# A change to a kernel

A Trainium2 kernel in Tile for eight cores. Each change is traced through the code before it is run; then its result is given, and at the end why.

## The inputs

From the reference program:

~~~python
D_MODEL = 1024
BATCH = 1
SEQ = 1024
DEPTH = 2
GRID_W = 64
CTX_LEN = 256
N_MIXERS = 2
HEAD_DIM = 64
NORM_EPS = 1e-6
ATTN_SCALE = HEAD_DIM ** -0.5
A_HEADS = 16
A_KV_HEADS = 4
A_GROUP = A_HEADS // A_KV_HEADS
A_WIDTH = A_HEADS * HEAD_DIM
A_KV_WIDTH = A_KV_HEADS * HEAD_DIM
A_IN = 2 * A_WIDTH + 2 * A_KV_WIDTH
ROPE_THETA = 10000.0
ROPE_AXIS_DIM = HEAD_DIM // 2
ROPE_HALF = ROPE_AXIS_DIM // 2
Q_BLOCK = 128
B_HEADS = 16
B_WIDTH = B_HEADS * HEAD_DIM
B_IN = 4 * B_WIDTH
WIN_R = 8
WIN_C = 16
N_A_LAYERS = (DEPTH + N_MIXERS - 1) // N_MIXERS
N_B_LAYERS = DEPTH // N_MIXERS
kernel_name = "hybrid_gqa_natten_prefix_dit"
_drawn_inputs = setup_float32
def setup_float32(seed: int = 0) -> dict:
    key = jax.random.key(0)
    ks = jax.random.split(key, 20)
    f32 = jnp.float32
    d = D_MODEL
    nrm = lambda k, shp, s: (jax.random.normal(k, shp, f32) * s)
    return {
        "x": nrm(ks[0], (BATCH, SEQ, d), 1.0),
        "c": nrm(ks[1], (BATCH, d), 1.0),
        "ctx": nrm(ks[2], (BATCH, CTX_LEN, d), 1.0),
        "c_ctx": nrm(ks[3], (d,), 1.0),
        "norm_g": 1.0 + nrm(ks[4], (DEPTH, d), 0.02),
        "w_mod": nrm(ks[5], (DEPTH, d, 3 * d), 0.5 * d ** -0.5),
        "b_mod": nrm(ks[6], (DEPTH, 3 * d), 0.01),
        "a_w_in": nrm(ks[7], (N_A_LAYERS, d, A_IN), d ** -0.5),
        "a_q_norm_g": 1.0 + nrm(ks[8], (N_A_LAYERS, HEAD_DIM), 0.02),
        "a_k_norm_g": 1.0 + nrm(ks[9], (N_A_LAYERS, HEAD_DIM), 0.02),
        "a_w_out": nrm(ks[10], (N_A_LAYERS, A_WIDTH, d), A_WIDTH ** -0.5),
        "b_w_in": nrm(ks[11], (N_B_LAYERS, d, B_IN), d ** -0.5),
        "b_rpb": nrm(ks[12], (N_B_LAYERS, B_HEADS, 2 * WIN_R - 1, 2 * WIN_C - 1), 0.02),
        "b_w_out": nrm(ks[13], (N_B_LAYERS, B_WIDTH, d), B_WIDTH ** -0.5),
        "final_norm_g": 1.0 + nrm(ks[14], (d,), 0.02),
    }
def setup_float32(seed=0):
    import zlib
    import numpy as np
    out = dict(_drawn_inputs(seed))
    spreads = {}
    factors = {'ctx': 3.171,
     'norm_g': 8.0,
     'b_mod': 8.0,
     'a_q_norm_g': 8.0,
     'a_k_norm_g': 8.0,
     'b_rpb': 59.029,
     'final_norm_g': 8.337}
    for name, (base, spread) in spreads.items():
        noise = np.random.default_rng([zlib.crc32(name.encode()), seed]).standard_normal(out[name].shape)
        drawn = base * np.exp(spread * noise) if base else spread * noise
        out[name] = __import__('jax').numpy.asarray(drawn.astype(out[name].dtype))
    for name, factor in factors.items():
        out[name] = (out[name] * factor).astype(out[name].dtype)
    return out
def setup_inputs():
    return {k: jnp.asarray(v).astype(jnp.bfloat16) for k, v in setup_float32(0).items()}
~~~

## The kernel

This version passes the check below. Parts that the changes do not touch are left out, as marked.

~~~python
import numpy as np
import ml_dtypes
from concourse import bass, mybir
F32 = mybir.dt.float32
F32R = mybir.dt.float32r
F16 = mybir.dt.float16
BF = mybir.dt.bfloat16
ACT = mybir.ActivationFunctionType
ALU = mybir.AluOpType
AX = mybir.AxisListType
G8 = [list(range(8))]
NEG = -30000.0
# ... lines 13 to 19 stand in the diff
        "b_rpb": (None, CORES, None, None),
    }
def _tables():
    p = np.arange(128)
# ... lines 24 to 30 stand in the diff
    tab = np.zeros((8, 128, 2, 160), np.float32)
    for r in range(8):
        tab[r, :, 0, :128] = cos[:, 128 * r:128 * r + 128]
        tab[r, :, 0, 128:] = 1.0
# ... lines 35 to 41 stand in the diff
    ms = np.where(ok, 0.0, NEG)
    mt = ms.T
    ch = np.zeros((128, 832), np.float32)
    ch[:, 0:128] = ident
    ch[:, 128:192] = 1.0
    ch[:, 192:256] = np.concatenate([mt, mt])
    ch[:, 256:320] = np.concatenate([ms, ms])
    j = np.arange(31)[:, None]
    y = np.arange(256)[None]
    ch[0:31, 320:576] = (y - 48 - j) % 64 == 0
    ch[0:31, 576:832] = (78 - y - j) % 64 == 0
    cb = np.zeros((128, 192), np.float32)
    cb[:, 0:128] = ident
# ... lines 55 to 58 left out
    return tab, cf, ch.astype(np.float16), cb.astype(ml_dtypes.bfloat16)
# ... lines 60 to 62 left out
def kernel(tc, ins, outs):
    nc = tc.nc
    out = outs[0]
    V, S, P, T = nc.vector, nc.scalar, nc.gpsimd, nc.tensor
# ... lines 67 to 71 left out
    pid = nc.sync.partition_id()
    with tc.sbuf_pool(name="w", bufs=1) as wp, tc.sbuf_pool(name="k", bufs=1) as kp, \
            tc.sbuf_pool(name="t", bufs=2) as tp, \
            tc.psum_pool(name="pa", bufs=2) as pa, tc.psum_pool(name="pb", bufs=4) as pb:
        def bank(shape, dt=F32, name="bk"):
            return pb.tile(shape, dt, name=name, tag="bk")
        def big(shape, dt=F32, name="bg"):
            return pa.tile(shape, dt, name=name, tag="bg")
        S.preload_act_table_set("natural_log_exp_and_others")
        dma = nc.sync.dma_start
        def after(d, ref):
            tc.add_manual_dep(d.ins, ref.ins.name, mybir.DependencyInfo(
                mybir.DependencyClass.Sync, mybir.DependencyReason.DATA), reason="queue order")
        xci = kp.tile([128, 2, 1024], BF, name="xci", tag="VC")
        xin, cin = xci[:, 0], xci[0:32, 1]
# ... lines 87 to 99 stand in the diff
        wav = ins["a_w_in"][0].rearrange("(k p) c -> p k c", p=128)
        wbv = ins["b_w_in"][0].rearrange("(k p) c -> p k c", p=128)
        dma(out=cb[:], in_=cb_d[:, :])
# ... lines 103 to 109 stand in the diff
        for u, nm in enumerate(("a_q_norm_g", "a_k_norm_g")):
            dma(out=vec2[22 + u:23 + u, :].rearrange("o (v d) -> o v d", v=2),
                in_=ins[nm][:, :].unsqueeze(1).broadcast_to([1, 2, 64]))
        dma(out=rp[:], in_=ins["b_rpb"][0].rearrange("h a b -> (h a) b"))
        dma(out=ch[:], in_=ch_d[:, :])
        dma(out=cf[:], in_=cf_d[:, :])
        dma(out=wa[:, :, 1024:1280], in_=wav[:, :, 1024:1280])
        idb, idf, idh = cb[:, 0:128], cf[:, 0:128], ch[:, 0:128]
        ones64 = ch[:, 128:192]
        onr = kp.tile([128, 128], F32R, name="onr")
        blr = kp.tile([128, 128], F32R, name="blr")
        one_f = tp.tile([128, 128], F32, name="one_f", tag="lnv")
        V.memset(one_f[:], 1.0)
        V.tensor_copy(onr[:], one_f[:])
        V.tensor_copy(blr[:], cf[:, 128:256])
        epsc = kp.tile([128, 1], F32, name="epsc")
        V.memset(epsc[:], 1e-6)
        c44 = kp.tile([128, 1], F32, name="c44")
        V.memset(c44[:], 44.0)
        vps = bank([128, 16], BF, "vps")
# ... lines 130 to 134 left out
        S.activation(sc[:, 1], sc[:, 0], ACT.Exp, scale=-1.0)
        S.activation(sc[:, 2], sc[:, 1], ACT.Ln, bias=1.0)
        S.activation(sc[:, 1], sc[:, 2], ACT.Exp, scale=-1.0)
# ... lines 138 to 142 left out
        def matvec(l):
            ps = bank([128, 3, 4], name="mps")
# ... lines 145 to 149 left out
        def modloc(l, ps):
            loc = kp.tile([128, 3, 2], F32, name=f"mloc{l}")
            tmp = kp.tile([128, 3, 2], F32, name=f"mtmp{l}")
            V.tensor_copy(tmp[:], ps[:, :, 0:2])
            V.tensor_add(loc[:], tmp[:], ps[:, :, 2:4])
            V.tensor_add(loc[:], loc[:],
                         vt[:, 16 + 3 * l:19 + 3 * l].unsqueeze(2).broadcast_to([128, 3, 2]))
            al = kp.tile([128, 8, 3, 2], F32, name=f"mall{l}")
            return loc, al
        def modsend(cc, recv, loc, al):
            return cc.remote_dma_broadcast_einops(
                al[:].rearrange("p r s v -> p r (s v)"), loc[:].rearrange("p s v -> p (s v)"),
                remote_sem=recv, repeat="R p f -> S p R f")
        def modfin(l, al):
# ... lines 164 to 168 left out
            for v in range(2):
                ref = V.scalar_tensor_tensor(a[:, v], m[:, 8:16, v], 1.0, gn, ALU.add, ALU.mult)
# ... lines 171 to 174 left out
        sq0 = tp.tile([128, 8, 160], F32R, name="sq0", tag="x5")
        xp = bank([128, 8, 128], BF, "xp")
        xc = bank([128, 8, 32], BF, "xc")
        for k in range(8):
            T.transpose(xc[:, k, :], cin[:, 128 * k:128 * k + 128], idb[0:32, 0:32])
        for k in range(8):
            T.transpose(xp[:, k, :], xin[:, 128 * k:128 * k + 128], idb)
        V.tensor_copy(xT[:, :, 128:160], xc[:])
        S.activation(sq0[:, :, 128:160], xc[:], ACT.Square)
        for k in (0, 4):
            V.tensor_copy(xT[:, k:k + 4, 0:128], xp[:, k:k + 4])
            S.activation(sq0[:, k:k + 4, 0:128], xp[:, k:k + 4], ACT.Square)
# ... lines 187 to 189 left out
        def rstd_from(ps, name):
            lnv = tp.tile([128, 160], F32, name="lnv", tag="lnv")
            rb = kp.tile([128, 160], F32, name=name)
            S.activation(lnv[:], ps[:], ACT.Ln, scale=1.0 / 1024, bias=epsc[:])
            S.activation(rb[:], lnv[:], ACT.Exp, scale=-0.5)
            return rb
        vps2 = bank([128, 32], BF, "vps2")
# ... lines 197 to 201 left out
        rps0 = bank([128, 160], name="rps")
        ssq_mm(rps0, sq0, 0, 8)
        warm = bank([128, 512], name="warm")
        for k in range(9):
            T.matmul(warm[:], idb, xin[:, 0:512], start=True, stop=True)
        loc0, al0 = modloc(0, mps0)
        with tc.collective(replica_groups=G8, shared_outs=[al0[:]], sems=1) as cc:
            (recv,) = cc.sems
            inc = modsend(cc, recv, loc0, al0)
            cc.wait_inc(recv, inc, acquire=[al0[:]])
        rb0 = rstd_from(rps0, "rb0")
        h32 = tp.tile([128, 8, 160], F32, name="xn", tag="x5")
        for k in (0, 4):
            V.tensor_mul(h32[:, k:k + 4], xT[:, k:k + 4], rb0[:].unsqueeze(1).broadcast_to([128, 4, 160]))
# ... lines 216 to 223 left out
        for t_, v_ in ((QB, 0.0), (KBC, 1.0), (KB, 1.0)):
            P.memset(t_[64:128], v_)
        wm.append(wp.tile([128, 8, 384], BF, name="wm1", tag="wm"))
        for d in (
                dma(out=tab[:], in_=tab_d[bass.ds(pid, 1)].rearrange("o p a b -> (o p) a b")),
                dma(out=wa[:, :, 1280:1536], in_=wav[:, :, 1280:1536]),
                dma(out=wm[1][:], in_=wmv[1]),
                dma(out=wa[:, :, 0:512], in_=wav[:, :, 0:512]),
                dma(out=wa[:, :, 512:1024], in_=wav[:, :, 512:1024])):
            after(d, mod_ref)
        hhi = kp.tile([128, 8, 160], F16, name="hhi", tag="hhi")
        hlo = kp.tile([128, 8, 160], F16, name="hlo", tag="hlo")
# ... lines 236 to 238 left out
        for k in range(8):
            S.activation(h32[:, k, 0:128], h32[:, k, 0:128], ACT.Identity, scale=a0[:, 0, k:k + 1],
                         bias=sh0[:, 0, k:k + 1])
            if k % 2:
                kk = slice(k - 1, k + 1)
# ... lines 244 to 254 left out
        def qk_proj(cols, n, pool=bank):
            ps = pool([128, n, 160], name="qps")
            for k in range(8):
                for m in range(n):
                    w_ = wa[:, k, cols + 128 * m:cols + 128 * m + 128]
                    T.matmul(ps[:, m, :], w_, hhi[:, k], start=(k == 0 and m == 0), stop=False,
                             skip_group_check=True)
                    T.matmul(ps[:, m, :], w_, hlo[:, k], start=False, stop=(k == 7), skip_group_check=True)
            return ps
        class Tail:
            def __init__(self, ps, n, u):
# ... lines 266 to 268 left out
                self.rs = tp.tile([128, n, 160], F32, name="rs", tag="rs")
            def a(self):
                n, ps = self.n, self.ps
                sq = tp.tile([128, n, 160], F32R, name="qsq", tag="qsq")
# ... lines 273 to 305 left out
        VA = kp.tile([128, 8, 256], F16, name="VA", tag="VA")
        VC = kp.tile([32, 8, 256], F16, name="VC", tag="VC")
# ... lines 308 to 315 left out
        QA = kp.tile([128, 8, 2, 160], F16, name="QA", tag="QA")
# ... lines 317 to 331 left out
        mx = kp.tile([128, 16, 3], F32, name="mx")
# ... lines 333 to 367 left out
        def gated(g, o_, n_, sl_):
            rl = tp.tile([128, 2, n_], F32, name="rl", tag=f"rl{n_}")
# ... lines 370 to 375 left out
        def qab(g):
            return (QA[:, 2 * g:2 * g + 2].rearrange("p a b t -> p (a b) t"),
                    QB[:, 2 * g:2 * g + 2].rearrange("p a b t -> p (a b) t"))
        pts, ols, cqs = {}, {}, {}
        def st_(g, c2):
            qa, qb = qab(g)
            st = big([128, 2, 4, 128], name="st")
# ... lines 383 to 386 left out
            pt = tp.tile([128, 2, 2, 2, 128], F16, name="pt", tag="pt")
            S.activation(pt[:].rearrange("p u a b t -> p (u a b t)"), st[:].rearrange("p u a t -> p (u a t)"),
                         ACT.Exp)
            pts[g, c2] = pt
        def pv_(g, c2):
            if c2 == 0:
                ols[g] = bank([128, 2, 2, 128], name="ol")
            for u in range(2):
                kc = 2 * c2 + u
                for par in range(2):
                    T.matmul(ols[g][:, par], vx(g, kc, par), pts[g, c2][:, u, :, par, :],
                             start=(kc == 0 and par == 0), stop=(kc == 9), skip_group_check=True)
        def cst_(g):
            qa, qb = qab(g)
            cq = bank([128, 384], name="cq") if g < 3 else big([128, 384], name="cq")
# ... lines 402 to 405 left out
            ptc = tp.tile([128, 2, 2, 2, 32], F16, name="ptc", tag="ptc")
            S.activation(ptc[:].rearrange("p u a b t -> p (u a b t)"), cq[:, 0:256], ACT.Exp)
            cqs[g] = (cq, ptc)
        def cpv_(g):
            cq, ptc = cqs[g]
            olc = cq[:, 256:384].rearrange("p (q a t) -> p q a t", q=2, a=2)
            for u in range(2):
                for par in range(2):
                    T.matmul(olc[:, par], vx(g, 8 + u, par), ptc[:, u, :, par, :], start=(u == 0 and par == 0),
                             stop=(u == 1), skip_group_check=True)
        def fin_(g):
            gated(g, ols[g], 128, slice(0, 128))
            gated(g, cqs[g][0][:, 256:384].rearrange("p (q a t) -> p q a t", q=2, a=2), 32, slice(128, 160))
        raw = [kp.tile([128, 64, 30], F16, name=f"raw{d}", tag=f"raw{d}") for d in range(2)]
        rpf = kp.tile([31, 2, 32], F16, name="rpf")
        def bias_raw0():
            rps = bank([31, 2, 32], name="rpps")
# ... lines 423 to 425 left out
        def bias_raw(i):
            d, q4 = i // 4, i % 4
            b0 = 320 + 256 * d
            ps = bank([128, 16, 30], name="bps")
# ... lines 430 to 433 left out
            S.copy(raw[d][:, 16 * q4:16 * q4 + 16], ps[:])
        def bias_tables():
# ... lines 436 to 439 left out
            for d, Be in ((0, BTe), (1, BSe)):
                for h in range(2):
                    for rho in range(2):
                        pr = slice(64 * rho, 64 * rho + 64)
                        st = h * 15 + 1 - rho
                        P.tensor_add(Be[pr, h], raw[d][pr, :, st:st + 14].rearrange("p c f -> p f c"),
                                     ch[pr, 192 + 64 * d:256 + 64 * d].unsqueeze(1).broadcast_to([64, 14, 64]))
            P.tensor_copy(BTi[:], BTe[:, :, 2:12])
            P.memset(BTi[:, :, 0], NEG)
            P.memset(BTi[64:128, :, 1], NEG)
            P.memset(BTi[0:64, :, 9], NEG)
            P.memset(BSi[:, :, 576:832], 0.0)
            BSv = BSi[:, :, 0:576].rearrange("p h (e c) -> p h e c", c=64)
            P.tensor_copy(BSv, BSe[:, :, 2:11])
            P.memset(BSv[0:64, :, 8], NEG)
            P.memset(BSv[64:128, :, 0], NEG)
            return BTe, BTi, BSe, BSi
        sz = kp.tile([128, 8, 160], F16, name="sz", tag="sz")
        def silu_from(dst, ps, n):
            zc = kp.tile([128, n], F32, name="zc", tag="zc")
            ze = tp.tile([128, n], F32, name="ze", tag="ze")
            S.activation(zc[:], ps, ACT.Relu, bias=c44[:])
            S.activation(ze[:], zc[:], ACT.Exp, scale=-1.0, bias=c44[:])
            S.activation(ze[:], ze[:], ACT.Ln, bias=1.0)
            S.activation(ze[:], ze[:], ACT.Exp, scale=-1.0)
            return lambda: V.tensor_mul(dst, ze[:], ps)
        def z_(b):
            n = (3, 3, 2)[b]
            ps = bank([128, n, 160], name="zps")
            for m in range(n):
                for k in range(8):
                    c_ = 1536 + 128 * (3 * b + m)
                    T.matmul(ps[:, m, :], wa[:, k, c_:c_ + 128], hhi[:, k], start=(k == 0), stop=(k == 7))
            return silu_from(sz[:, 3 * b:3 * b + n].rearrange("p a b -> p (a b)"), ps[:].rearrange("p a b -> p (a b)"), n * 160)
        ENG = mybir.EngineType
        with tc.manual_schedule(engines={ENG.PE, ENG.Activation, ENG.DVE, ENG.Pool}):
            for t_ in (VXa[0], VXa[1], VX2):
                P.memset(ones_of(t_), 1.0)
                P.memset(t_[:, :, 512:576], 1.0)
            with tc.collective(replica_groups=G8, shared_outs=[KAB[:, 0:5120], VA[:], VC[:], al1[:]], sems=1) as cc:
                (recv,) = cc.sems
                inc = cc.remote_dma_broadcast_einops(
                    KA.rearrange("p r g t -> p r (g t)"), ks[:].rearrange("p m a t -> p (m a t)"),
                    remote_sem=recv, repeat="R p f -> S p R f")
                inc += cc.remote_dma_broadcast_einops(VA[:], vsb[:], remote_sem=recv, repeat="R p f -> S p R f")
                inc += cc.remote_dma_broadcast_einops(VC[:], vcs[:], remote_sem=recv, repeat="R p f -> S p R f")
                inc += modsend(cc, recv, loc1, al1)
                tl = [None] * 4
                qps = [qk_proj(0, 2, big), qk_proj(256, 2, big)]
                tl[0] = Tail(qps[0], 2, 0)
                tl[0].a()
                for d in (
                        dma(out=wa[:, :, 1536:2048], in_=wav[:, :, 1536:2048]),
                        dma(out=wa[:, :, 2048:2560], in_=wav[:, :, 2048:2560])):
                    after(d, tl[0].sq_ref)
                tl[0].b()
                qps.append(qk_proj(512, 2, big))
                cc.wait_inc(recv, inc, acquire=[KAB[:, 0:5120], VA[:], VC[:], al1[:]])
            for a in range(4):
                dma(out=VC2[32 * a:32 * a + 32], in_=VC[:].rearrange("p (b a) c -> p a b c", a=4)[:, a])
# ... lines 500 to 509 stand in the diff
                after(dma(out=wbA[:, :, 512 * a:512 * a + 512], in_=wbv[:, :, c_:c_ + 512]), kref)
            after(dma(out=wbB[:], in_=wbv[:, :, 2560:3072]), kref)
            max_j(0, 0)
            tl[1] = Tail(qps[1], 2, 0)
            tl[1].a()
            for r in range(4):
                P.tensor_copy(KB[0:64, r], KA[64:128, r, :, 0:128])
            max_j(0, 1)
            qps.append(qk_proj(768, 2, big))
# ... lines 519 to 525 left out
            for r in range(4, 8):
                P.tensor_copy(KB[0:64, r], KA[64:128, r, :, 0:128])
            P.tensor_copy(KBC[0:64], KC[64:128])
            P.tensor_copy(v_of(VX2), VC2[:].rearrange("p c (g d) -> p c g d", g=4))
# ... lines 530 to 538 left out
            for g in range(4):
                for c2 in range(5):
# ... lines 541 to 577 left out
                            yproj(2, range(6))
                    if g == 3 and c2 == 0:
                        y3 = [bank([128, n, 160], name="yps") for n in (3, 3, 2)]
                        def yproj(b, ks_):
                            for k in ks_:
                                for m in range((3, 3, 2)[b]):
                                    mm = 3 * b + m
                                    T.matmul(y3[b][:, m], wao[:, k, 128 * mm:128 * mm + 128], zo[:, k],
                                             start=(k == 0 and m == 0), stop=(k == 7), skip_group_check=True)
                    if s_ == 6:
# ... lines 588 to 594 stand in the diff
                        V.tensor_mul(dg[:], idh.unsqueeze(1).broadcast_to([128, 8, 128]),
                                     gt1[:, 0].unsqueeze(2).broadcast_to([128, 8, 128]))
                    if s_ in (11, 12):
                        a = s_ - 11
# ... lines 599 to 605 stand in the diff
            x1 = kp.tile([128, 8, 160], F32, name="x1")
            xa = tp.tile([128, 8, 162], F16, name="xa", tag="x5")
            sq1 = tp.tile([128, 8, 160], F32R, name="sq1", tag="x5")
            QT = kp.tile([128, 2, 1024], F16, name="QT", tag="VA")
            P.memset(QT[64:128], 0.0)
            for b in range(3):
                yproj(b, (6, 7))
            for v in range(2):
                V.tensor_copy(xa[:, :, 160 + v:161 + v], sh1[:, v].unsqueeze(2))
            for b, n in enumerate((3, 3, 2)):
                ms = slice(3 * b, 3 * b + n)
                for m in range(n):
                    mm = 3 * b + m
                    V.scalar_tensor_tensor(x1[:, mm, 0:128], y3[b][:, m, 0:128], gt0[:, 0, mm:mm + 1],
                                           xT[:, mm, 0:128], ALU.mult, ALU.add)
                    S.activation(xa[:, mm, 0:128], x1[:, mm, 0:128], ACT.Copy, scale=a1[:, 0, mm:mm + 1])
                cs = x1[:, ms, 128:160]
                V.tensor_mul(cs, y3[b][:, :, 128:160], gt0[:, 1, ms].unsqueeze(2).broadcast_to([128, n, 32]))
                V.tensor_add(cs, cs, xT[:, ms, 128:160])
                P.tensor_mul(xa[:, ms, 128:160], cs, a1[:, 1, ms].unsqueeze(2).broadcast_to([128, n, 32]))
                if b < 2:
                    P.tensor_mul(sq1[:, ms], x1[:, ms], x1[:, ms])
                else:
                    S.activation(sq1[:, ms], x1[:, ms], ACT.Square)
            KT = kp.tile([128, 2, 1280], F16, name="KT", tag="xT")
            P.memset(KT[64:128], 1.0)
            snd = kp.tile([128, 2, 8, 160], F16, name="snd", tag="QA")
            rcv = kp.tile([128, 2, 8, 160], F16, name="rcv", tag="QB")
            ks1, qs1, kr, qr = snd[:, 0], snd[:, 1], rcv[:, 0], rcv[:, 1]
            vs1 = kp.tile([128, 8, 160], F16, name="vs1", tag="sz")[:]
            vr = kp.tile([128, 8, 160], F16, name="vr", tag="raw0")[:]
            zs1 = kp.tile([128, 8, 128], F16, name="zs1", tag="KC")[:]
            sz1 = kp.tile([128, 8, 128], F16, name="sz1", tag="zo")[:]
            h1 = kp.tile([128, 8, 160], F16, name="h1")
# ... lines 640 to 646 stand in the diff
            def wV(m, k):
                return wA(2048)(m, k) if m < 4 else wbB[:, k, 128 * m - 512:128 * m - 384]
            def proj(pool, w_of, src, nt, b):
                m0, n = MB[b]
                ps = pool([128, n, nt], name="p1")
                for k in range(8):
                    for m in range(n):
                        T.matmul(ps[:, m], w_of(m0 + m, k), src[:, k, 0:nt], start=(k == 0 and m == 0),
                                 stop=(k == 7), skip_group_check=True)
                return ps
            def bc(n, w):
                return rb1[:, 0:w].unsqueeze(1).broadcast_to([128, n, w])
            pk = [proj(big, wA(0), xa, 162, 0), proj(big, wA(0), xa, 162, 1)]
            rps1 = bank([128, 160], name="rps1")
            ssq_mm(rps1, sq1, 0, 8)
            pk.append(proj(bank, wA(0), xa, 162, 2))
            rb1 = rstd_from(rps1, "rb1")
            for b in range(3):
                m0, n = MB[b]
                ms = slice(m0, m0 + n)
                tk = tp.tile([128, n, 160], F32, name="tk", tag="qg")
                V.tensor_mul(tk[:], pk[b][:, :, 0:160], bc(n, 160))
                V.tensor_add(ks1[:, ms, 0:128], tk[:, :, 0:128], pk[b][:, :, 160:161].broadcast_to([128, n, 128]))
# ... lines 670 to 675 stand in the diff
                V.tensor_add(h1[:, k:k + 2], th[:], shx[:, k:k + 2])
            for b in range(3):
                m0, n = MB[b]
                tk = tp.tile([128, n, 128], F32, name="tk", tag="qg")
# ... lines 680 to 686 stand in the diff
                s1[t] = [bank([128, 512], name="s1") for _ in range(2)]
                for h in range(2):
                    T.matmul(s1[t][h][:], QT[:, h, 128 * t:128 * t + 128], KT[:, h, 128 * c0:128 * c0 + 512],
                             start=True, stop=True)
                s2[t] = bank([128, 2, 256], name="s2")
                for h in range(2):
                    T.matmul(s2[t][:, h], QT[:, h, 128 * t:128 * t + 128], KT[:, h, 1024:1280], start=True, stop=True)
            def mr_mm(t, tx):
                s3[tx] = ps = bank([128, 384], name="s3")
                if tx < 8 and 2 <= tx <= 5:
                    c0 = LO[tx] // 2
                    for h in range(2):
                        T.matmul(ps[:, 256 + 64 * h:320 + 64 * h], QT[:, h, 128 * tx:128 * tx + 128],
                                 KT[:, h, 128 * c0 + 512:128 * c0 + 576], start=True, stop=True)
                if t >= 0:
                    for h in range(2):
                        T.matmul(ps[64:65, 128 * h:128 * h + 128], m1[:, t, h:h + 1], idh, start=True, stop=True)
                    S.activation(QT[64:65, :, 128 * t:128 * t + 128],
                                 ps[64:65, 0:256].rearrange("o (h t) -> o h t", h=2), ACT.Copy, scale=-1.0)
            def mx_red(t):
                inter = 2 <= t <= 5
                mx = tp.tile([128, 2, 3], F32, name="mx1", tag="mx1")
                w_ = 3 if inter else 2
                if inter:
                    for h in range(2):
                        V.tensor_tensor_reduce(junk[:, 0:64], s3[t][:, 256 + 64 * h:320 + 64 * h],
                                               BSi[:, h, 512:576], 1.0, -3e38, ALU.add, ALU.max, mx[:, h, 2:3])
                for h in range(2):
                    if inter:
                        b1 = BSi[:, h, 0:512]
# ... lines 717 to 723 stand in the diff
            def st1_(t):
                inter = 2 <= t <= 5
                u0, u1 = UL[t]
                nu = u1 - u0
                nb = nu + 2
                for h in range(2):
                    st = big([128, nb, 128], name="st1")
                    q = QT[:, h, 128 * t:128 * t + 128]
                    for i in range(nb):
                        kcol = 128 * (u0 + i) if i < nu else 1024 + 128 * (i - nu)
                        T.matmul(st[:, i], KT[:, h, kcol:kcol + 128], q, start=True, stop=(i >= nu))
                        if i < nu:
                            f0 = 2 * t - 2 * (u0 + i)
                            b_ = BTi[:, h, f0 + 4:f0 + 6] if inter else BTe[:, h, f0 + 6:f0 + 8]
                            T.matmul(st[:, i], idh, b_.rearrange("p f c -> p (f c)"), start=False, stop=True)
                    pt = tp.tile([128, 7, 128], F16, name=f"pt1{h}", tag=("pt", "pt1")[h])
                    S.activation(pt[:, 0:nb], st[:], ACT.Exp)
                    pts1[t, h] = pt
            def pv1_(t):
                u0, u1 = UL[t]
                nu = u1 - u0
                nb = nu + 2
                if t % 2 == 0:
                    olp[t // 2] = bank([128, 2, 2, 128], name="ol1")
                ol = olp[t // 2][:, t % 2]
                for i in range(nb):
                    vi = u0 + i if i < nu else 8 + i - nu
                    for h in range(2):
                        T.matmul(ol[:, h], V1[:, vi, 64 * h:64 * h + 128], pts1[t, h][:, i],
                                 start=(i == 0 and h == 0 and t % 2 == 0), stop=(i == nb - 1), skip_group_check=True)
            def gate1_(p):
                ol = olp[p]
                rl = tp.tile([128, 2, 128], F32, name="rl1", tag="rl128")
# ... lines 757 to 769 stand in the diff
                def xch(i, dst, src):
                    inc = cc.remote_dma_broadcast_einops(dst, src, remote_sem=cc.sems[i],
                                                         rearrange="R p S f -> S p R f")
                    cc.wait_inc(cc.sems[i], inc, acquire=[dst])
                xch(0, kr, ks1)
# ... lines 775 to 781 stand in the diff
                    m0, n = MB[b]
                    ps = proj(bank, wV, h1, 160, b)
                    S.copy(vs1[:, m0:m0 + n], ps[:])
# ... lines 785 to 791 stand in the diff
                    m0, n = MB[b]
                    ps = proj(big if b < 2 else bank, lambda m, k: wbZ[:, k, 128 * m:128 * m + 128], h1, 128, b)
                    return silu_from(zs1[:, m0:m0 + n].rearrange("p a b -> p (a b)"),
                                     ps[:].rearrange("p a b -> p (a b)"), n * 128)
                zm = zp(0)
                mx_mm(1)
                mr_mm(0, 9)
                mx_red(1)
                zm()
                zm = zp(1)
                zp2 = zp(2)
                zm()
                zp2()
# ... lines 805 to 860 stand in the diff
~~~

## The check

Each version is built for the chip and then run in the instruction-level simulator with its race detector on. The run must end, and the outputs must be finite and agree with the reference within bounds. A version can fail by a data race, a semaphore race, a deadlock, NaN or inf, wrong values, a read of memory that it has not written, or a refusal by the build. The simulator fills memory that was never written with NaN and refuses most reads of bytes that still belong to an earlier tile. Tile gives a tile its slot at its first write; tiles of one tag take their slots in the order in which the code first writes them, while other ready work may be reordered; a deadlock over slots is found when the kernel is built. The race detector takes semaphore waits and drains, with what follows from them, as order. Queue order serves between TensorE's matmuls and transposes, except in the row-tile case below; on another engine it does not order a compute instruction's write after an earlier compute instruction's read, whatever the distance. It also counts as data races, when nothing orders them, two engines on one PSUM bank and 32-partition quadrant, reads included; two matmuls from different row tiles of one tiling mode into one bank and quadrant; and two Pool instructions in which different Q7 cores both read or both write the same 16 partitions, the cores being counted from each operand's start partition. A wait on an engine's compute instruction covers its earlier compute instructions. Most reads of SBUF or PSUM bytes last written under another tensor's name are refused, padding included.

## Change 1, to the kernel above

~~~diff
--- before.py
+++ after.py
@@ -13,7 +13,6 @@
 CORES = ("core_a", "core_b", "hbm")
 def input_shard_spec():
     return {
-        "x": (None, CORES, None),
         "ctx": (None, CORES, None),
         "w_mod": (None, None, CORES),
         "b_mod": (None, CORES),
@@ -24,7 +23,8 @@
     d = p % 64
     axis, half, i = d // 32, (d % 32) // 16, d % 16
     inv = (10000.0 ** (-np.arange(0, 32, 2, dtype=np.float32) / 32)).astype(np.float32)
-    tok = np.arange(1024)
+    loc = np.arange(1024)
+    tok = 256 * (loc % 128 // 32) + 32 * (loc // 128) + loc % 32
     pos = np.stack([tok // 64, tok % 64]).astype(np.float32)
     ang = pos[axis] * inv[i][:, None]
     cos, sin = np.cos(ang), np.sin(ang) * np.where(half == 0, -1.0, 1.0)[:, None]
@@ -35,7 +35,8 @@
         tab[r, :, 1, :128] = sin[:, 128 * r:128 * r + 128]
     ident = np.eye(128, dtype=np.float32)
     block = (p[:, None] // 64 == p[None, :] // 64).astype(np.float32)
-    cf = np.concatenate([ident, block], 1)
+    same = (p[:, None] % 32 == p[None, :] % 32).astype(np.float32)
+    cf = np.concatenate([ident, block, same], 1)
     c = np.arange(64)
     c0 = np.clip(c - 8, 0, 48)
     ok = (c[None] >= c0[:, None]) & (c[None] < c0[:, None] + 16)
@@ -87,13 +88,13 @@
         vec = kp.tile([16, 128], BF, name="vec")
         vec2 = kp.tile([32, 128], BF, name="vec2")
         cb = kp.tile([128, 192], BF, name="cb")
-        cf = kp.tile([128, 256], F32, name="cf")
+        cf = kp.tile([128, 384], F32, name="cf")
         ch = kp.tile([128, 832], F16, name="ch")
         tab = kp.tile([128, 2, 160], F32, name="tab")
         wm = [wp.tile([128, 8, 384], BF, name="wm0", tag="wm")]
         wa = wp.tile([128, 8, 2560], BF, name="wa", tag="wa")
         wao = wp.tile([128, 8, 1024], BF, name="wao", tag="wao")
-        gfb = wp.tile([128, 1024], BF, name="gfb")
+        gfb = wp.tile([128, 256], BF, name="gfb")
         rp = kp.tile([30, 31], BF, name="rp")
         V.memset(vec2[:], 0.0)
         wmv = ins["w_mod"].rearrange("l (k p) c -> l p k c", p=128)
@@ -103,7 +104,9 @@
         dma(out=vec[0:8, :], in_=ins["c"][0].rearrange("(a b) -> a b", b=128))
         dma(out=vec[8:16, :], in_=ins["c_ctx"][:].rearrange("(a b) -> a b", b=128))
         dma(out=cin, in_=ins["ctx"][0])
-        dma(out=xin, in_=ins["x"][0])
+        xv = ins["x"][0].rearrange("(p r t) c -> p r t c", p=4, r=8)
+        for p_ in range(4):
+            dma(out=xin[32 * p_:32 * p_ + 32], in_=xv[p_, bass.ds(pid, 1)].rearrange("o t c -> (o t) c"))
         dma(out=wm[0][:], in_=wmv[0])
         dma(out=vec2[0:16, :], in_=ins["norm_g"][:, :].rearrange("l (a b) -> (l a) b", b=128))
         dma(out=vec2[16:22, :], in_=ins["b_mod"][:, :].rearrange("l (a b) -> (l a) b", b=128))
@@ -500,10 +503,10 @@
             ctx_k = KA[:, :, :, 128:160].rearrange("p r g t -> p g r t")
             q_out(tl[0].qg, 0, 2)
             kref = V.tensor_copy(KC[:].rearrange("p g (r t) -> p g r t", r=8), ctx_k)
-            for d in (
-                    dma(out=wao[:], in_=ins["a_w_out"][0].rearrange("(k p) c -> p k c", p=128)),
-                    dma(out=gfb[:], in_=ins["final_norm_g"][:].rearrange("(o c) -> o c", o=1).broadcast_to([128, 1024]))):
-                after(d, kref)
+            after(dma(out=wao[:], in_=ins["a_w_out"][0].rearrange("(k p) c -> p k c", p=128)), kref)
+            for j in range(4):
+                after(dma(out=gfb[32 * j:32 * j + 32],
+                          in_=ins["final_norm_g"][256 * j:256 * j + 256].unsqueeze(0).broadcast_to([32, 256])), kref)
             wbA = wp.tile([128, 8, 2560], BF, name="wbA", tag="wa")
             wbB = wp.tile([128, 8, 512], BF, name="wbB", tag="wm")
             for a, c_ in enumerate((1024, 1536, 0, 512, 2048)):
@@ -588,7 +591,7 @@
                         shx = kp.tile([128, 8, 160], F16, name="shx", tag="hlo")
                         P.tensor_copy(shx[:, :, 0:128], sh1[:, 0].unsqueeze(2).broadcast_to([128, 8, 128]))
                         P.tensor_copy(shx[:, :, 128:160], sh1[:, 1].unsqueeze(2).broadcast_to([128, 8, 32]))
-                        gb = kp.tile([128, 1024], F16, name="gb", tag="VC")
+                        gb = kp.tile([128, 256], F32, name="gb", tag="VC")
                         dg = kp.tile([128, 8, 128], F16, name="dg", tag="zc")
                         on16 = kp.tile([128, 128], F16, name="on16")
                         V.memset(on16[:], 1.0)
@@ -599,7 +602,9 @@
                         ps = bank([128, 512], name="gps")
                         T.matmul(ps[:], on16[:], dg[:, 4 * a:4 * a + 4].rearrange("p a b -> p (a b)"),
                                  start=True, stop=True)
-                        S.copy(gb[:, 512 * a:512 * a + 512], ps[:])
+                        for j in range(2):
+                            q_ = slice(64 * a + 32 * j, 64 * a + 32 * j + 32)
+                            S.copy(gb[q_], ps[q_, 256 * j:256 * j + 256])
             wbZ = kp.tile([128, 8, 1024], BF, name="wbZ", tag="KAB")
             for a in range(2):
                 dma(out=wbZ[:, :, 512 * a:512 * a + 512], in_=wbv[:, :, 3072 + 512 * a:3584 + 512 * a])
@@ -640,7 +645,7 @@
             ogt = kp.tile([128, 2, 8, 128], F16, name="ogt", tag="raw1")
             og, oT = ogt[:, 0], ogt[:, 1]
             m1 = kp.tile([128, 8, 2], F16, name="m1")
-            junk = kp.tile([128, 512], F16, name="junk", tag="hhi")
+            junk = kp.tile([128, 768], F16, name="junk", tag="hhi")
             MB = ((0, 3), (3, 3), (6, 2))
             def wA(base):
                 return lambda m, k: wbA[:, k, base + 128 * m:base + 128 * m + 128]
@@ -670,6 +675,16 @@
                 V.tensor_add(ks1[:, ms, 128:160], tk[:, :, 128:160],
                              pk[b][:, :, 161:162].broadcast_to([128, n, 32]))
             pq = [proj(pool, wA(1024), xa, 162, b) for b, pool in enumerate((bank, bank, big))]
+            V1 = tp.tile([128, 10, 192], F16, name="V1", tag="x5")
+            x1t = tp.tile([128, 4, 256], F32, name="x1t", tag="x5")
+            xtp = big([128, 4, 256], name="xtp")
+            for p_ in range(4):
+                for kk in range(2):
+                    for j in range(4):
+                        T.matmul(xtp[32 * j:32 * j + 32, p_, 128 * kk:128 * kk + 128],
+                                 x1[:, 2 * j + kk, 32 * p_:32 * p_ + 32], idf, start=(p_ % 2 == 0 and kk == 0),
+                                 stop=True, skip_group_check=True)
+            S.copy(x1t[:], xtp[:])
             for k in range(0, 8, 2):
                 th = tp.tile([128, 2, 160], F32, name="th", tag="rot")
                 V.tensor_mul(th[:], xa[:, k:k + 2, 0:160], bc(2, 160))
@@ -680,7 +695,6 @@
                 V.scalar_tensor_tensor(tk[:], pq[b][:, :, 0:128], 0.125, bc(n, 128), ALU.mult, ALU.mult)
                 V.scalar_tensor_tensor(qs1[:, m0:m0 + n, 0:128], pq[b][:, :, 160:161].broadcast_to([128, n, 128]),
                                        0.125, tk[:], ALU.mult, ALU.add)
-            V1 = tp.tile([128, 10, 192], F16, name="V1", tag="x5")
             s1, s2, s3 = {}, {}, {}
             def mx_mm(t):
                 c0 = LO[t] // 2
@@ -717,7 +731,7 @@
                     else:
                         e0 = LO[t] - 2 * t + 7 - 1
                         b1 = BSe[:, h, e0:e0 + 8].rearrange("p e c -> p (e c)")
-                    V.tensor_tensor_reduce(junk[:], s1[t][h][:], b1, 1.0, -3e38, ALU.add, ALU.max, mx[:, h, 0:1])
+                    V.tensor_tensor_reduce(junk[:, 0:512], s1[t][h][:], b1, 1.0, -3e38, ALU.add, ALU.max, mx[:, h, 0:1])
                 V.reduce_max(mx[:, :, 1], s2[t][:], axis=AX.X)
                 V.reduce_max(m1[:, t], mx[:, :, 0:w_], axis=AX.X)
             pts1, olp = {}, {}
@@ -757,13 +771,47 @@
                 S.activation(rl[0:64], ol[64:128, :, 0], ACT.Ln)
                 S.activation(rl[64:128], ol[0:64, :, 1], ACT.Ln)
                 S.activation(rl[:], rl[:], ACT.Exp, scale=-1.0)
-                V.tensor_mul(rl[:], rl[:], sz1[:, 2 * p:2 * p + 2])
+                rv = rl[:].rearrange("p t (s u) -> p (t s) u", u=32)
+                V.tensor_mul(rv, rv, sz1[:, :, 32 * p:32 * p + 32])
                 for h in range(2):
                     r_ = slice(64 * h, 64 * h + 64)
-                    V.tensor_mul(og[r_, 2 * p:2 * p + 2], ol[r_, :, h], rl[r_])
-            late = wp.tile([128, 16384], F16, name="late", tag="wa")
-            wo2 = late[:, 0:8192].rearrange("p (k c) -> p k c", k=8)
-            RA = late[:, 8192:16384].bitcast(BF).rearrange("p (r c) -> p r c", r=8)
+                    V.tensor_mul(og[r_, :, 32 * p:32 * p + 32].rearrange("p (t s) u -> p t s u", t=2),
+                                 ol[r_, :, h].rearrange("p t (s u) -> p t s u", u=32),
+                                 rl[r_].rearrange("p t (s u) -> p t s u", u=32))
+            RA = wp.tile([128, 4, 8, 256], BF, name="RA", tag="wa")
+            fins = {}
+            def oq_(p, cc, sem):
+                dst = oT[:, :, 32 * p:32 * p + 32]
+                inc = cc.remote_dma_broadcast_einops(dst, og[:, :, 32 * p:32 * p + 32], remote_sem=sem,
+                                                     rearrange="R p S f -> S p R f")
+                cc.wait_inc(sem, inc, acquire=[dst])
+            def fin_mm(p):
+                fins[p] = ps = bank([128, 256], name="fin")
+                for k in range(8):
+                    for j in range(4):
+                        T.matmul(ps[32 * j:32 * j + 32, :], oT[:, k, 32 * p:32 * p + 32],
+                                 wbo[:, k, 256 * j:256 * j + 256], start=(k == 0), stop=(k == 7),
+                                 skip_group_check=True)
+            def fin_norm(p):
+                y = tp.tile([128, 256], F32, name="y", tag="qsq")
+                sqj = junk[:, 512:768]
+                ssq = tp.tile([128, 4], F32, name="ssq", tag="mx1")
+                V.tensor_mul(y[:], fins[p][:], gb[:])
+                V.tensor_add(y[:], y[:], x1t[:, p])
+                S.activation(sqj, y[:], ACT.Square, accum_out=ssq[:, 0:1])
+                pss = bank([128, 1], name="pss")
+                T.matmul(pss[:], cf[:, 256:384], ssq[:, 0:1], start=True, stop=True)
+                S.activation(ssq[:, 1:2], pss[:], ACT.Ln, scale=1.0 / 1024, bias=epsc[:])
+                S.activation(ssq[:, 2:3], ssq[:, 1:2], ACT.Exp, scale=-0.5)
+                res = tp.tile([128, 256], BF, name="res", tag="rs")
+                V.scalar_tensor_tensor(res[:], y[:], ssq[:, 2:3], gfb[:], ALU.mult, ALU.mult)
+                return res
+            def res_out(p, res, cc, sem):
+                inc = cc.remote_dma_broadcast_einops(RA[:, p], res[:], remote_sem=sem, repeat="R p f -> S p R f")
+                cc.wait_inc(sem, inc, acquire=[RA[:, p]])
+                for j in range(4):
+                    dma(out=out[0].rearrange("(p r t) (j c) -> p j t r c", p=4, r=8, j=4)[p, j],
+                        in_=RA[32 * j:32 * j + 32, p])
             wbo = wp.tile([128, 8, 1024], BF, name="wbo", tag="wao")
             wbov = ins["b_w_out"][0].rearrange("(k p) c -> p k c", p=128)
             with tc.collective(replica_groups=G8, shared_outs=[kr, qr, vr, sz1], sems=4) as cc:
@@ -775,7 +823,8 @@
                 xch(1, qr[:, :, 0:128], qs1[:, :, 0:128])
                 for h in range(2):
                     r_ = slice(64 * h, 64 * h + 64)
-                    V.tensor_copy(KT[0:64, h, 0:1024].rearrange("p (r t) -> p r t", r=8), kr[r_, :, 0:128])
+                    V.tensor_copy(KT[0:64, h, 0:1024].rearrange("p (a r t) -> p a r t", a=4, r=8),
+                                  kr[r_, :, 0:128].rearrange("p r (a t) -> p a r t", a=4))
                     V.tensor_copy(KT[0:64, h, 1024:1280].rearrange("p (r t) -> p r t", r=8), kr[r_, :, 128:160])
                 V.memset(V1[:, :, 64:128], 1.0)
                 for b in range(3):
@@ -785,7 +834,8 @@
                 xch(2, vr, vs1)
                 for h in range(2):
                     r_ = slice(64 * h, 64 * h + 64)
-                    q_ref = V.tensor_copy(QT[0:64, h].rearrange("p (r t) -> p r t", r=8), qr[r_, :, 0:128])
+                    q_ref = V.tensor_copy(QT[0:64, h].rearrange("p (a r t) -> p a r t", a=4, r=8),
+                                          qr[r_, :, 0:128].rearrange("p r (a t) -> p a r t", a=4))
                 mx_mm(0)
                 mx_red(0)
                 def zp(b):
@@ -805,56 +855,36 @@
                 xch(3, sz1, zs1)
                 vt1 = bank([128, 8, 128], F16, name="vt1")
                 vt2 = bank([128, 2, 128], F16, name="vt2")
+                vn = kp.tile([128, 10, 128], F16, name="vn", tag="hlo")
+                V.tensor_copy(vn[:, 0:8].rearrange("p (a i) (s t) -> p a (i s) t", a=4, s=4),
+                              vr[:, :, 0:128].rearrange("p r (a t) -> p a r t", a=4))
+                V.tensor_copy(vn[:, 8:10].rearrange("p i (s t) -> p (i s) t", s=4), vr[:, :, 128:160])
                 for r in range(8):
-                    T.transpose(vt1[:, r], vr[:, r, 0:128], idh)
-                for r in range(8):
-                    T.transpose(vt2[32 * (r % 4):32 * (r % 4) + 32, r // 4], vr[:, r, 128:160], idh)
+                    T.transpose(vt1[:, r], vn[:, r], idh)
+                for r in range(2):
+                    T.transpose(vt2[:, r], vn[:, 8 + r], idh)
                 for h in range(2):
                     V.tensor_copy(V1[:, 0:8, 128 * h:128 * h + 64], vt1[:, :, 64 * h:64 * h + 64])
                     V.tensor_copy(V1[:, 8:10, 128 * h:128 * h + 64], vt2[:, :, 64 * h:64 * h + 64])
             for a in range(2):
                 d = dma(out=wbo[:, 4 * a:4 * a + 4], in_=wbov[:, 4 * a:4 * a + 4])
                 after(d, q_ref)
-            for t in range(9):
-                if t < 8:
-                    st1_(t)
-                    mr_mm(t + 1 if t < 7 else -1, t + 2)
-                    if t < 6:
-                        mx_mm(t + 2)
-                        mx_red(t + 2)
-                    P.tensor_mul(wo2[:, t], wbo[:, t], gb[:])
-                if t > 0:
-                    pv1_(t - 1)
-                    if t % 2 == 0:
-                        gate1_(t // 2 - 1)
-            with tc.collective(replica_groups=G8, shared_outs=[oT], sems=1) as cc:
-                inc = cc.remote_dma_broadcast_einops(oT, og, remote_sem=cc.sems[0], rearrange="R p S f -> S p R f")
-                cc.wait_inc(cc.sems[0], inc, acquire=[oT])
-            fin = big([128, 2, 512], name="fin")
-            for a in range(2):
-                for k in range(4):
-                    T.matmul(fin[:, a, 128 * k:128 * k + 128], x1[:, 4 * a + k, 0:128], idf, start=(k == 0), stop=False,
-                             skip_group_check=True)
-            for a in range(2):
-                for k in range(8):
-                    T.matmul(fin[:, a], oT[:, k], wo2[:, k, 512 * a:512 * a + 512], start=False, stop=(k == 7),
-                             skip_group_check=True)
-            ssq = kp.tile([128, 4], F32, name="ssq")
-            V.memset(ssq[:], 0.0)
-            sqj = kp.tile([128, 512], F16, name="sqj", tag="hhi")
-            for a in range(2):
-                S.activation(sqj[:], fin[:, a], ACT.Square, accum_out=ssq[:, a:a + 1])
-            V.tensor_add(ssq[:, 2:3], ssq[:, 0:1], ssq[:, 1:2])
-            S.activation(ssq[:, 3:4], ssq[:, 2:3], ACT.Ln, scale=1.0 / 1024, bias=epsc[:])
-            S.activation(ssq[:, 3:4], ssq[:, 3:4], ACT.Exp, scale=-0.5)
-            res = kp.tile([128, 1024], BF, name="res", tag="QA")
-            for a in range(2):
-                V.scalar_tensor_tensor(res[:, 512 * a:512 * a + 512], fin[:, a], ssq[:, 3:4],
-            gfb[:, 512 * a:512 * a + 512], ALU.mult, ALU.mult)
-            with tc.collective(replica_groups=G8, shared_outs=[RA], sems=1) as cc:
-                (recv,) = cc.sems
-                inc = cc.remote_dma_broadcast_einops(RA, res[:], remote_sem=recv, repeat="R p f -> S p R f")
-                cc.wait_inc(recv, inc, acquire=[RA])
-            for a in range(2):
-                nc.sync.dma_start(out=out[0].rearrange("(r p) c -> p r c", p=128)[:, 4 * a:4 * a + 4],
-                                  in_=RA[:, 4 * a:4 * a + 4])
+            with tc.collective(replica_groups=G8, shared_outs=[oT, RA[:]], sems=8) as cc:
+                for t in range(9):
+                    if t < 8:
+                        st1_(t)
+                        mr_mm(t + 1 if t < 7 else -1, t + 2)
+                        if t < 6:
+                            mx_mm(t + 2)
+                            mx_red(t + 2)
+                    if t > 0:
+                        pv1_(t - 1)
+                        if t % 2 == 0:
+                            gate1_(t // 2 - 1)
+                            oq_(t // 2 - 1, cc, cc.sems[t // 2 - 1])
+                    if t > 2 and t % 2:
+                        p_ = (t - 3) // 2
+                        fin_mm(p_)
+                        res_out(p_, fin_norm(p_), cc, cc.sems[4 + p_])
+                fin_mm(3)
+                res_out(3, fin_norm(3), cc, cc.sems[7])
~~~

### Trace

1. Hunks in order.
 - Shard spec: `"x"` leaves it.
 - `_tables`: `tok` is permuted; `cf` gains `same` (256 to 384 columns).
 - Tiles: `cf` grows by 512 B, `gfb` shrinks to [128,256].
 - Loads: `xin` by four DMAs indexed by `pid`, `gfb` by four.
 - `gb` becomes [128,256] F32 (tag "VC"), filled by four 32-partition copies.
 - `junk` is 768 wide (tag "hhi").
 - `V1` moves up; `x1t` (tag "x5") and `xtp` (tag "bg") are new.
 - `gate1_` reindexes `og` and `sz1`; `late` and `wo2` go; `RA` takes tag "wa".
 - New `oq_`, `fin_mm`, `fin_norm`, `res_out`.
 - `KT` and `QT` copies are permuted; `vn` (tag "hlo") precedes the transposes.
 - One collective with eight semaphores wraps the final loop; the old tail and its `ssq` memset go.

2. Token order. `xv[p_, bass.ds(pid, 1)]` puts token 256p+32r+t at local 32p+t on core r. `tok` at loc=128r+32p+t gives 256p+32r+t: loc=0 gives 0, loc=160 (r=1, p=1) gives 288, loc=1023 gives 1023. The RoPE table matches. Is `x` whole on each core? `c` and `a_w_in` are absent from the spec and read whole, so an absent key means the full tensor; `rearrange` then sees 1024 rows.

3. `KT`, `QT`. Output "p (a r t)" is column 256a+32r+t; the source is `kr[r_, r, 32a+t]`. Columns are thus in natural order, which the bias tables and `LO` need. Each operand is partition plus three free dims. Context columns stay 32r+t.

4. `vn`. "p (a i) (s t) -> p a (i s) t" with i stride 128 and s stride 32 merges (4·32=128). Tile 2a+i, column 32s+t takes `vr[:, 4i+s, 32a+t]`, token 256a+128i+32s+t. Context: tile 8+i, column 32s+t is 32(4i+s)+t. `vn` is 10·128·2=2560 B, equal to `hlo`. `shx` is last read by the `h1` adds, which precede `vn` on VectorE and on which `vr` depends.

5. `gate1_(p)`. Query tiles 2p and 2p+1 hold r=4t+s at local 32p+u. `rv` has (t s) as r and meets `sz1[:, :, 32p:32p+32]`, both [128,8,32]. `og` splits r into t, s; `ol[r_, :, h]` and `rl[r_]` split 128 into s, u. Each multiply has at most one PSUM input, and `rl` with `sz1` both start at partition 0. The values line up.

6. `xtp`: 4·256·4=4096 B, two banks, the size of `st`. For j the output is partitions 32j..32j+31, lhsT [128,32], rhs `idf`. Does a start clear a neighbour? p_=0, kk=0 starts each quadrant j of bank 0; kk=1 and p_=1 find clear bits and overwrite; p_=2, kk=0 starts bank 1. The PSUM page of the Trainium skill makes clearing per bank × quadrant, so the four j do not disturb one another. `xtp[32j+t, p_, 128kk+c]` is feature 256j+128kk+c. Column start 32j is a legal tile position.

7. Tag "x5", two slots. First writes: ..., `xa`, `sq1`, `x1t` (`S.copy`), then `V1` (memset in the later collective). `sq1` is last read by `ssq_mm(rps1, ...)`, earlier on TensorE than `xtp`, so one slot comes free. Even if `x1t` had to take the slot of `xa`, its readers are the `pk` and `pq` projections and `V.tensor_mul(th...)`, none needing that copy. `V1` takes the other after the `th` reads. Nothing of this tag follows. `x1t` 4096 B and `V1` 3840 B fit 5120.

8. Tag "bg": `pk[0]`, `pk[1]`, `pq[2]`, `xtp`. The first two are freed by the `ks1` loop on VectorE, which waits only for `rb1` and `pk`. No cycle.

9. `gb`, `gfb`. For a, j: partitions 64a+32j, columns 512a+256j, so quadrant 2a+j holds features 256(2a+j). `gfb[32j]` likewise. Both are fully written before reading. ScalarE starts at 0, 32, 64, 96.

10. `fin_mm(p)`: k=0 starts each quadrant, later k accumulates, k=7 stops. `oT` F16 against `wbo` BF16: `T.matmul(ps[:, m, :], w_, hhi[:, k]...)` has the same mix. `fin[32j+t, c]` is feature 256j+c, as in `gb` and `x1t[:, p]`. Applying the gate after the product replaces `wo2`.

11. `fin_norm`. `pss[m]` sums `ssq[k]` over k%32 = m%32, four partitions, giving all 1024 features. Is `ssq` read before written, the memset being gone? The activation pages give an accumulator that adds along the free dim and an output of it; nothing there reads the destination first, so column 0 is written by the Square. Columns 1 and 2 are written before use, column 3 never read. This rests on that output overwriting. `sqj` is `junk[:, 512:768]`, disjoint from the `0:512` and `0:64` that VectorE writes.

12. Tag "bk", four slots, TensorE first writes in program order. At t=2, `ol1`, `s3[4]`, two `s1` fill four, and `s2` waits for `s3`; `mx_red(4)` reads `s3` first on VectorE and the ScalarE copy of it is independent of `s2`, so it is freed. t=3: `s3[5]`, `s1`, `s1`, `s2`, then `ol1`, `fin`, `pss` need slots that `mx_red(5)` frees, earlier on VectorE. `fin` is freed by the `y` multiply, `pss` by the Ln, both before the t=4 work on their engines. t=4: `ol1` held, `s3[6]` freed by its ScalarE copy, so `s2` fits. t=7 and the tail create no new `s1` or `s2`.

13. Cross-core order. `oq_(0)` at t=2, `fin_mm(0)` at t=3, then t=5, t=7, and the end for 3, each after its `oq_`. Each exchange has its own semaphore: 0 to 3 for `oq_`, 4 to 7 for `res_out`, so no wait can be met by another's increments. Every send depends only on earlier exchanges. `acquire=[dst]` orders `fin_mm` after the data; `acquire=[RA[:, p]]` orders the output DMAs.

14. Shared buffers. `RA` is 4·8·256·2=16384 B in the slot of `wbA`, whose last read is `wV` in the preceding collective; `shared_outs` includes `RA[:]` before any peer writes. `oT` and `og` are disjoint halves of `ogt`, and quarters of 32 columns never overlap. `res` has two buffers under tag "rs". How the builder tracks the sender's read is in unseen code.

15. Output: `[p, j]` is [32 t, 8 r, 256 c] against `RA[32j:32j+32, p]`, row 256p+32r+t, column 256j+c. All 1024 rows and columns are covered.

16. Weighing. Layouts, bank starts, slots and semaphores close. The riskiest new access is the accumulator output into an uncleared `ssq`, closed by `accum_out=ssq[:, 0:1]` being a write; next are the fp32 column-tiled `xtp` matmuls, closed by `start=(p_ % 2 == 0 and kk == 0)`. The forecast is a pass, with residual doubt over the long-lived collective.

Verdict before the run: it passes the check (chance of passing: 75 in 100).

### Result

The version passed the check.

## Why change 1 passed

A near version deadlocked:

~~~text
concourse.bass_interp.DeadlockException: Deadlock detected!
Tile sqj_2322 (needed by I-2326, InstActivation from kernel.py::801) is waiting for a slot of tag 'hhi' of pool 'k' (bufs=1); all of that tag's slots are held by junk_1602.
If the tiles on a line above must be live at the same time, raise bufs= for their tag or give some of them another tag.
Core 0, ins I-2328, InstMatmult from kernel.py::803 deadlocked waiting for instruction I-2326, InstActivation from kernel.py::801 to complete in instruction I-2328
Core 0, ins I-2329, InstActivation from kernel.py::804 deadlocked waiting for instruction I-2328, InstMatmult from kernel.py::803 to complete in instruction I-2329
[cut]
~~~

From that version to this one:

~~~diff
--- before.py
+++ after.py
@@ -646,5 +646,5 @@
             og, oT = ogt[:, 0], ogt[:, 1]
             m1 = kp.tile([128, 8, 2], F16, name="m1")
-            junk = kp.tile([128, 512], F16, name="junk", tag="hhi")
+            junk = kp.tile([128, 768], F16, name="junk", tag="hhi")
             MB = ((0, 3), (3, 3), (6, 2))
             def wA(base):
@@ -732,5 +732,5 @@
                         e0 = LO[t] - 2 * t + 7 - 1
                         b1 = BSe[:, h, e0:e0 + 8].rearrange("p e c -> p (e c)")
-                    V.tensor_tensor_reduce(junk[:], s1[t][h][:], b1, 1.0, -3e38, ALU.add, ALU.max, mx[:, h, 0:1])
+                    V.tensor_tensor_reduce(junk[:, 0:512], s1[t][h][:], b1, 1.0, -3e38, ALU.add, ALU.max, mx[:, h, 0:1])
                 V.reduce_max(mx[:, :, 1], s2[t][:], axis=AX.X)
                 V.reduce_max(m1[:, t], mx[:, :, 0:w_], axis=AX.X)
@@ -795,9 +795,9 @@
             def fin_norm(p):
                 y = tp.tile([128, 256], F32, name="y", tag="qsq")
-                sqj = kp.tile([128, 256], F16, name="sqj", tag="hhi")
+                sqj = junk[:, 512:768]
                 ssq = tp.tile([128, 4], F32, name="ssq", tag="mx1")
                 V.tensor_mul(y[:], fins[p][:], gb[:])
                 V.tensor_add(y[:], y[:], x1t[:, p])
-                S.activation(sqj[:], y[:], ACT.Square, accum_out=ssq[:, 0:1])
+                S.activation(sqj, y[:], ACT.Square, accum_out=ssq[:, 0:1])
                 pss = bank([128, 1], name="pss")
                 T.matmul(pss[:], cf[:, 256:384], ssq[:, 0:1], start=True, stop=True)
~~~

The place where it could most easily have broken is the scratch output of the Square in `fin_norm`, which now runs inside the loop that still calls `mx_red`. Tag "hhi" of pool "k" has one slot, and the `mx_red` calls need `junk` in it from the first to the last, `mx_red(7)` at t=5. `fin_norm(0)` runs at t=3, after `mx_red(5)` but before `mx_red(6)` and `mx_red(7)`.

The near version wrote `sqj = kp.tile([128, 256], F16, name="sqj", tag="hhi")`, a second tile of that tag. Its message says `sqj_2322`, needed by I-2326, waits for the slot held by `junk_1602`. The matmul I-2328 waits for I-2326, and the activation I-2329 for I-2328. The rest is cut. The likely closure is that `junk` cannot be released until later `mx_red` calls, which stand behind the stalled `fin_norm` work in the manually ordered queues.

This version allocates no further tile of that tag: `sqj = junk[:, 512:768]` lies in a tile already held, widened by `junk = kp.tile([128, 768], F16, name="junk", tag="hhi")`. `junk[:, 0:512]` keeps VectorE's scratch off those columns. The 1536 B fit the slot, since `hhi` takes 8·160·2=2560 B.

The deciding rule, from the task's check and the message: a tile takes a slot at its first write, and with one buffer the earlier tile must be finished.

On a chip. No chip run of this version is shown, and a pass in the simulator leaves that open.

The trace in hindsight. The forecast was right. Step 11 reached the deciding line but tested it only for overlap: `sqj` is `junk[:, 512:768]`, disjoint from `0:512` and `0:64`. It did not ask why it is no tile of its own, and the slot steps 7, 8 and 12 cover "x5", "bg" and "bk", not "hhi".

Step 12's count at t=2 holds: `ol1`, made at t=1 by `pv1_(0)`, stays held until `gate1_(0)` at the end of t=2, so with `s3[4]` and two `s1` it fills the four slots.

The run settles the doubts on the unset `ssq`, the `xtp` starts and the long collective, for the simulator only. Step 14 left the sender's read of `res` to unseen code.

To carry over. When per-block tail work moves into a loop that still uses a one-buffer scratch tile, check that its own scratch is not a second tile of that tag while the first still has later writes; disjoint columns of the held tile need no new slot.
